# A change to a kernel

A Trainium2 kernel in raw Bass for eight cores. Each change is traced through the code before it is run; then its result is given, and at the end why.

## The inputs

From the reference program:

~~~python
D_MODEL = 1024
BATCH = 8
SEQ = 2048
DEPTH = 1
PLE_DIM = 256
D_FF = 2816
CONV_CH = 512
CONV_K = 3
SSM_WIDTH = 512
SSM_GROUP = 16
SSM_GROUPS = SSM_WIDTH // SSM_GROUP
SSM_STATE = 64
ALPHA = (2.0 * DEPTH) ** 0.25
BETA = (8.0 * DEPTH) ** -0.25
LN_EPS = 1e-5
IN_COLS = 3 * CONV_CH + SSM_WIDTH + 2 * D_MODEL
def setup_inputs(seed: int = 0) -> dict:
    key = jax.random.key(seed)
    ks = jax.random.split(key, 40)
    f32 = jnp.float32
    nrm = lambda k, shape, s: (jax.random.normal(k, shape, f32) * s)
    L = DEPTH
    def gain(k):
        return 1.0 + nrm(k, (L, D_MODEL), 0.01)
    def bias(k, n=D_MODEL):
        return nrm(k, (L, n), 0.01)
    n_idx = jnp.arange(SSM_STATE, dtype=f32)
    lam_re = -0.5 + nrm(ks[20], (L, SSM_GROUPS, SSM_STATE), 0.01)
    lam_im = math.pi * n_idx[None, None, :] + nrm(ks[21], (L, SSM_GROUPS, SSM_STATE), 0.01)
    log_step = jax.random.uniform(ks[22], (L, SSM_GROUPS), f32,
                                  math.log(0.001), math.log(0.1))
    return {
        "x": jax.random.normal(ks[0], (BATCH, SEQ, D_MODEL), f32),
        "p": jax.random.normal(ks[1], (DEPTH, BATCH, SEQ, PLE_DIM), f32),
        "ffn1_w_in": nrm(ks[2], (L, D_MODEL, 2 * D_FF), D_MODEL ** -0.5),
        "ffn1_w_out": nrm(ks[3], (L, D_FF, D_MODEL), BETA * D_FF ** -0.5),
        "ln1_g": gain(ks[4]),
        "ln1_b": bias(ks[5]),
        "mix_w_in": nrm(ks[6], (L, D_MODEL, IN_COLS), D_MODEL ** -0.5),
        "conv_w": nrm(ks[7], (L, CONV_K, CONV_CH), CONV_K ** -0.5),
        "conv_b": bias(ks[8], CONV_CH),
        "conv_w_out": nrm(ks[9], (L, CONV_CH, D_MODEL), BETA * CONV_CH ** -0.5),
        "ssm_lam_re": lam_re,
        "ssm_lam_im": lam_im,
        "ssm_log_step": log_step,
        "ssm_b_re": nrm(ks[23], (L, SSM_GROUPS, SSM_STATE, SSM_GROUP), (2.0 * SSM_GROUP) ** -0.5),
        "ssm_b_im": nrm(ks[24], (L, SSM_GROUPS, SSM_STATE, SSM_GROUP), (2.0 * SSM_GROUP) ** -0.5),
        "ssm_c_re": nrm(ks[25], (L, SSM_GROUPS, SSM_GROUP, SSM_STATE), (2.0 * SSM_STATE) ** -0.5),
        "ssm_c_im": nrm(ks[26], (L, SSM_GROUPS, SSM_GROUP, SSM_STATE), (2.0 * SSM_STATE) ** -0.5),
        "ssm_d": nrm(ks[27], (L, SSM_GROUPS, SSM_GROUP), 1.0),
        "ssm_w_glu": nrm(ks[28], (L, SSM_WIDTH, 2 * D_MODEL), BETA * SSM_WIDTH ** -0.5),
        "mix_w_out": nrm(ks[29], (L, D_MODEL, D_MODEL), BETA * D_MODEL ** -0.5),
        "ln2_g": gain(ks[10]),
        "ln2_b": bias(ks[11]),
        "ffn2_w_in": nrm(ks[12], (L, D_MODEL, 2 * D_FF), D_MODEL ** -0.5),
        "ffn2_w_out": nrm(ks[13], (L, D_FF, D_MODEL), BETA * D_FF ** -0.5),
        "ln3_g": gain(ks[14]),
        "ln3_b": bias(ks[15]),
        "ple_w_in": nrm(ks[16], (L, PLE_DIM, D_MODEL), BETA * PLE_DIM ** -0.5),
        "ple_w_gate": nrm(ks[17], (L, D_MODEL, D_MODEL), D_MODEL ** -0.5),
        "ln4_g": gain(ks[18]),
        "ln4_b": bias(ks[19]),
    }
~~~

## The kernel

This version passes the check below. Parts that the changes do not touch are left out, as marked.

~~~python
import math
from contextlib import ExitStack
import numpy as np
import concourse.bass as bass
import concourse.mybir as mybir
from concourse.bass_utils import run_bass_kernel_spmd
F32 = mybir.dt.float32
BF16 = mybir.dt.bfloat16
U8 = mybir.dt.uint8
AF = mybir.ActivationFunctionType
ALU = mybir.AluOpType
D = 1024
SEQ = 2048
DFF = 2816
NF = DFF // 128
NJ = NF // 2
PLE = 256
# ... lines 18 to 27 stand in the diff
KB = 1024
def chunk_of(k):
    return [i for i, (a, b) in enumerate(WCH) if a <= k < b][0]
def mixer_order():
    def cc(ct):
        return [("cc", ct, th) for th in range(2)]
    def cb(ct):
        return [("cb", ct, th) for th in range(2)]
    def gx(ft):
        return [("gx", ft, th) for th in range(2)]
    def gc(ft):
        return [("gc", ft, th) for th in range(2)]
    def su(a, b):
        return [("su", s) for s in range(a, b)]
    def half(th):
        return [("cc", 0, th), ("cc", 1, th)]
    out = half(0) + su(0, 4) + half(1) + su(4, 7) + cb(0) + su(7, 8) + [("ut", q) for q in range(4)]
    out += [("e", 0)] + cc(2) + cb(1) + gx(0) + [("e", 1)] + cc(3) + cb(2) + gx(1) + [("e", 2)] + cb(3) + [("e", 3)]
    out += gx(2) + gx(3) + gc(0) + gc(1) + gc(4) + gc(5) + gc(6) + gc(7) + [("y", 0), ("y", 1)] + gc(2)
    out += [("y", 2), ("y", 3)]
    out += gc(3) + [("st", kt) for kt in range(4)]
    for ft, th in MERGE:
# ... lines 50 to 67 stand in the diff
            if s > 0:
# ... lines 69 to 81 stand in the diff
        embed_at = {3: (0,), 4: (1,), 5: (2, 3), 6: (4,), 7: (5, 6)}
        for s in range(8):
            out.append(("o", m, 1, s))
            if s > 0:
# ... lines 86 to 92 stand in the diff
def banks_of_uses():
    out, last, seen, b = {}, {}, [0] * 8, 0
    for k in psum_order():
        n = 1 if k[0] in ONE_BANK or k[0] == "gc" and k[2] < PRE else 2
        if b + n > 8:
            b = 0
        out[k] = (b, seen[b], [p for p in {last[i]: 0 for i in range(b, b + n) if i in last}])
        seen[b] += 1
        last.update((i, k) for i in range(b, b + n))
        b = (b + n) % 8
    return out
BANKS = banks_of_uses()
def weight_order():
    out = []
    for m in range(2):
# ... lines 108 to 112 left out
        out += [(("cc", m, 0), c), (("su", m), a), (("cb", m), b), (("cc", m, 1), c)]
# ... lines 114 to 116 left out
        out += [(("pg", m, 0), c), (("pg", m, 1), b)]
# ... lines 118 to 122 left out
def last_use_of_weights(key):
# ... lines 124 to 127 left out
    if key[0] == "su":
        return ("su", key[1], 7)
# ... lines 130 to 135 left out
    return ("pg", key[1], 7)
LN_SEQ = [{"o": (k[1], 2 * k[-2]), "mo": (k[1], 1), "pe": (k[1], 3)}[k[0]] + (k[-1],)
          for k in psum_order() if k[0] in ("o", "mo", "pe")]
LN_N = {k: i for i, k in enumerate(LN_SEQ)}
def tile_no(m, ln, s):
    return LN_N[m, ln, s]
def build_program():
# ... lines 143 to 145 left out
        return nc.dram_tensor(name, list(shape), F32, kind="ExternalInput").ap()
# ... lines 147 to 150 left out
    wo_d = [din("ffn%d_w_out" % i, (128, NF, D)) for i in (1, 2)]
    lng_d = [din("ln%d_g" % i, (1, D)) for i in range(1, 5)]
    lnb_d = [din("ln%d_b" % i, (1, D)) for i in range(1, 5)]
# ... lines 154 to 167 left out
    OFF = {}
# ... lines 169 to 185 left out
    def misc(shape, dtype=F32):
        nonlocal mo
        n = 1
        for s in shape:
            n *= s
        v = view(mo, dtype, shape)
        mo = (mo + n * (4 if dtype == F32 else 2) + 63) // 64 * 64
        return v
# ... lines 194 to 197 left out
    H = view(R1o, BF16, [NF, 1024])
    WOUT = view(R2o, BF16, [NF, 1024])
    WS = [view(OFF["R3"] + 8 * KB * i, BF16, [4096]) for i in range(3)] + [view(R2o + 36 * KB, BF16, [4096])]
    WS8 = [w.rearrange("p (k c) -> p k c", k=8) for w in WS]
    TOEP = view(OFF["S5C"], BF16, [32, 128])
    PT = view(OFF["S5C"] + 8 * KB, BF16, [32, 2, 64])
    QB = view(OFF["S5C"] + 16 * KB, BF16, [16, 2, 128])
    CSP = view(OFF["S5C"], F32, [2, 16, 129])
    IDF = misc([128])
    IDB = misc([128], BF16)
    XBo = mo
    MASK4 = misc([512])
    PWR = misc([2, 16, 8])
    mo = max(mo, XBo + 4 * KB)
    XB = [view(XBo + 2 * KB * i, BF16, [1024]) for i in range(2)]
    CW = misc([4, 4])
    VH = misc([2, 4, 2])
    SC = misc([16, 2])
    RHO = misc([16])
    P128 = misc([2, 16])
    CT = misc([2, 16, 2])
    DSK = misc([32])
    LNS = [misc([6]) for _ in range(2)]
    HALFPI = misc([1])
    ZZ1o = mo
    SM = misc([22, 16])
    PW = misc([2, 16, 9])
    mo = ZZ1o + 4160
    TO = mo
    TMPA = [misc([512]) for _ in range(2)]
    EPS4 = misc([1])
# ... lines 229 to 234 stand in the diff
    QN = view(OFF["X"] + 16 * KB, F32, [16, 2, 128])
    PNB = view(OFF["X"] + 16 * KB, BF16, [16, 2, 128])
    TMASK = view(OFF["X"] + 24 * KB, F32, [2, 4, 128])
    TA = view(R2o, F32, [16, 128])
    (LR, LI, LS, DT, AA, TH, MAG, ZR, ZI, T1, T2, T3, T4,
     AR, DEN, WR, WI, ER, NI, IR, II) = [SM[:, i, :] for i in range(21)]
    CS = view(R1o, F32, [2, 16, 128])
    SU4 = view(R1o + 16 * KB, BF16, [32, 8, 16])
    UT = view(R1o + 24 * KB, BF16, [32, 128])
    V = view(R1o + 32 * KB, F32, [16, 2, 128])
    TR = [view(R1o + 48 * KB + 4 * KB * i, F32, [4, 2, 128]) for i in range(2)]
    SBF = view(R1o + 56 * KB, BF16, [16, 2, 128])
    CBZ = view(R1o + 64 * KB, BF16, [4, 1024])
# ... lines 248 to 256 left out
    HF = view(R1o, F32, [NF, 512])
    WPI, PTT = [H[:, 6:22, 128 * i:128 * i + 128].rearrange("p (k a) c -> p k a c", k=2) for i in range(2)]
    GB4 = [HF[:, 6:22, 64 * i:64 * i + 64] for i in (2, 3)]
    EEp = [view(ZZ1o, F32, [16, 64]), HF[:, 6:22, 256:320]]
# ... lines 261 to 263 left out
    PSALL = es.enter_context(nc.psum_tensor("psall", [128, 4096], F32))
    def bank(key, h=0):
        b = BANKS[key][0] + h
        return PSALL[:, 512 * b:512 * b + 512]
    def pair(key):
        b = BANKS[key][0]
        return PSALL[:, 512 * b:512 * b + 1024]
# ... lines 271 to 303 left out
    s_tm = sem("mixer_tmp")
    s_sbf = sem("sbf_done")
    s_silu = sem("silu_done")
    s_sig = sem("sigmoid_done")
    s_conv = sem("conv_done")
    s_z0 = sem("conv_first_term")
    def full(eng, key):
        eng.wait_ge(s_full, PSN[key] + 1)
    def free(ins, key):
        ins.then_inc(s_free[BANKS[key][0]], 1)
    def wait_freed(eng, key):
        eng.wait_ge(s_free[BANKS[key][0]], BANKS[key][1] + 1)
    x_v = x_d.rearrange("(m c s) d -> m c s d", m=2, s=8)
# ... lines 317 to 323 stand in the diff
        sp.wait_ge(s_pw, 1)
        sp.dma_start(out=cs_d, in_=CSP[:, :, :, 0:128]).then_inc(s_cs[0], 16)
        for m in range(2):
            for ln in range(3):
                if ln == 1:
                    if m == 0:
                        sp.wait_ge(s_cs[0], 16)
                    full(sp, ("o", m, 0, 7))
                    sp.dma_start(out=CS, in_=cs_d).then_inc(s_cs[1], 16)
                if ln == 1:
                    sp.wait_ge(s_tm, 16 * m + 4)
                elif ln == 2:
                    sp.wait_ge(s_y, tile_no(m, 1, 7) + 1)
                elif m == 1:
                    sp.wait_ge(s_y, tile_no(0, 2, 7) + 1)
                else:
                    sp.wait_ge(s_ptdv, 2)
                sp.dma_start(out=GB[:, 0, :], in_=lng_d[ln][0].partition_broadcast(128)).then_inc(s_gb, 16)
                sp.dma_start(out=GB[:, 1, :], in_=lnb_d[ln][0].partition_broadcast(128)).then_inc(s_gb, 16)
                if ln == 0:
                    if m == 0:
                        wait_freed(sp, ("tp", 3))
                    else:
                        full(sp, ("f", 1, 0, 8, 0))
                    for s in range(8):
                        if m == 1:
                            sp.wait_ge(s_out[s], 16)
                        sp.dma_start(out=X[:, s, :], in_=x_v[m, :, s, :]).then_inc(s_x[s], 16)
            for i, src in enumerate((lng_d[3], lnb_d[3])):
                full(sp, ("o", m, 1, 2 + i))
                sp.dma_start(out=GB4[i], in_=src[0].partition_broadcast(128).rearrange("p (a b) -> p a b", a=16)
                             ).then_inc(s_gb4, 16)
            for s in range(8):
                a = 0
                if m == 1 and s == 7:
                    a = 512
                    sp.wait_ge(s_last, 1)
                    sp.dma_start(out=o_v[m, :, s, 0:a], in_=X[:, s, 0:a]).then_inc(s_out[s], 16)
                sp.wait_ge(s_y, tile_no(m, 3, s) + 1)
                sp.dma_start(out=o_v[m, :, s, a:1024], in_=X[:, s, a:1024]).then_inc(s_out[s], 16)
        for s in range(8):
            sp.wait_ge(s_out[s], 32 if s < 7 else 48)
    def pool_program(pool):
        def load_f(m, st, j, halves=(0, 1)):
# ... lines 368 to 374 left out
        def load(key, src):
# ... lines 376 to 379 left out
            pool.dma_start(out=WS[i][:, 0:n], in_=src).then_inc(s_ws[i], 16)
# ... lines 381 to 383 left out
        def load_xt(m, th, a=0, b=512):
            pool.dma_start(out=XT[:, :, th * 512 + a:th * 512 + b],
                           in_=xt_d[m, th].rearrange("p (k c) -> p k c", k=8)[:, :, a:b]).then_inc(s_xt[th], 16)
        def rstd(m, ln, s):
            n = tile_no(m, ln, s)
# ... lines 389 to 392 left out
        for h, s_half in enumerate((s_xt[0], s_xt_k)):
# ... lines 394 to 405 left out
        for m in range(2):
            for st in range(2):
# ... lines 408 to 422 left out
                if st == 0:
                    load(("cc", m, 0), mcc_d[0])
                    load(("su", m), msu_d)
# ... lines 426 to 433 left out
                    pool.wait_ge(s_sbf, 4 * m + 4)
# ... lines 435 to 441 left out
            for hf in range(2):
                load(("pg", m, hf), pwg_d[hf])
            if m == 0:
                load_f(1, 0, 0)
            for _, ln, s in [k for k in LN_SEQ if k[0] == m and k[1] >= 2]:
                if ln == 2 and s == 0:
                    full(pool, ("o", m, 1, 0))
                    pool.dma_start(out=WPI, in_=pwi_d.rearrange("p (k a c) -> p k a c", k=2, a=8)).then_inc(s_wpi, 16)
                if ln == 2 and s == 1:
                    full(pool, ("o", m, 1, 1))
                    pool.dma_start(out=PTT, in_=pt_d[m].rearrange("p (k a c) -> p k a c", k=2, a=8)).then_inc(s_p, 16)
                if m == 0 and ln == 2 and s == 7:
                    full(pool, ("o", 0, 1, 7))
                    load_f(1, 0, 1)
                if m == 0 and ln == 3 and s == 3:
                    full(pool, ("pg", 0, 3))
                    load_xt(1, 0)
                if m == 0 and ln == 3 and s == 6:
                    full(pool, ("pg", 0, 6))
                    load_xt(1, 1, 0, 384)
                if m == 0 and ln == 3 and s == 7:
                    full(pool, ("pg", 0, 7))
# ... lines 464 to 466 left out
                rstd(m, ln, s)
    def pe_program(pe):
# ... lines 469 to 477 left out
        def transposes(m, ln, s):
            key = ("t", m, ln, s)
            pe.wait_ge(s_xb, 24 * m + 8 * (ln - 1) + s + 1)
            take(key)
            psb = bank(key).bitcast(BF16)
# ... lines 483 to 485 left out
        def ffn_unit(m, st, f, th):
# ... lines 487 to 497 left out
            for h in range(2):
                for k in range(8):
                    if (m, st, f, th, h, k) == (0, 0, 0, 0, 0, 4):
                        pe.wait_ge(s_xt_k, 16)
                    ins = pe.matmul(bank(key, h), lhsT=w[:, k, 128 * h:128 * h + 128], rhs=XT[:, k, th * 512:(th + 1) * 512],
                                    start=k == 0, stop=k == 7)
            ins.then_inc(s_full, 1)
        def ffn_out(m, st, s):
            key = ("o", m, st, s)
            take(key)
            for h in range(2):
                for k in range(NF):
# ... lines 510 to 513 left out
                    ins = pe.matmul(bank(key, h), lhsT=H[:, k, s * 128:(s + 1) * 128],
                                    rhs=WOUT[:, k, h * 512:(h + 1) * 512], start=k == 0, stop=k == NF - 1)
            ins.then_inc(s_full, 1)
        def tables_pt(q):
# ... lines 518 to 522 left out
            for i in range(8):
                gp, ri = 4 * q + i // 2, i % 2
                ins = pe.transpose(pair(("pt", q))[:, i * 128:(i + 1) * 128], PN[:, gp, ri, :], IDF)
            ins.then_inc(s_full, 1)
        def tables_tp(q):
# ... lines 528 to 530 left out
            for par in range(2):
                sl = slice(par * 64, (par + 1) * 64)
                for gpl in range(4):
                    gp = 4 * q + gpl
                    for ri in range(2):
                        ins = pe.matmul(bank(("tp", q), par)[:, gpl * 128:(gpl + 1) * 128], lhsT=PNB[sl, gp, ri, :],
                                        rhs=QB[sl, gp, ri, :], start=ri == 0, stop=ri == 1)
            ins.then_inc(s_full, 1)
        def mixer_use(m, key):
            kind, full_key = key[0], (key[0], m) + key[1:]
            b0 = bank(full_key, 0)
            b1 = bank(full_key, 1) if kind not in ONE_BANK and not (kind == "gc" and key[1] < PRE) else b0
            if kind == "su":
                s = key[1]
                w = WS8[weights(("su", m))]
# ... lines 546 to 550 left out
            elif kind == "cc":
# ... lines 552 to 557 left out
                for h in range(2):
                    c0 = 256 * h + (ct % 2) * 128
                    for k in range(8):
                        ins = pe.matmul(bank(full_key, h), lhsT=w[:, k, c0:c0 + 128],
# ... lines 562 to 569 left out
            elif kind == "ut":
                q = key[1]
                if q == 0:
                    for s in range(4, 8):
                        wait_freed(pe, ("su", m, s))
# ... lines 575 to 579 left out
            elif kind == "e":
# ... lines 581 to 583 left out
                for gpl in range(4):
                    for par in range(2):
                        g = 2 * (4 * q + gpl) + par
                        for ri in range(2):
                            c0 = gpl * 256 + ri * 128
                            ins = pe.matmul(pair(full_key)[par * 64:(par + 1) * 64, c0:c0 + 128],
                                            lhsT=PT[:, g, ri, :], rhs=UT[:, g, :], start=True, stop=True)
# ... lines 591 to 598 left out
            elif kind == "gc":
                ft, th = key[1:]
                hs = slice(th * 512, (th + 1) * 512)
                w = WS[weights(("gc", m, ft // 2))][:, 1536 * (ft % 2):1536 * (ft % 2) + 1536]
                wgc = w[:, 0:1024].rearrange("p (k c) -> p k c", k=8)
                wco = w[:, 1024:1536].rearrange("p (k c) -> p k c", k=4)
                if ft == 0 and th == 0:
                    for i in range(4):
                        wait_freed(pe, ("cb", m, 2 + i // 2, i % 2))
                take(full_key)
                if ft >= PRE:
                    for k in range(8):
                        pe.matmul(b0, lhsT=wgc[:, k, :], rhs=XT[:, k, hs], start=k == 0, stop=k == 7)
                for k in range(4):
# ... lines 613 to 630 stand in the diff
                take(full_key)
                psb = b0.bitcast(BF16)
                for t in range(8):
                    ins = pe.transpose(psb[:, t * 128:(t + 1) * 128], STM[:, t, kt * 128:(kt + 1) * 128], IDB)
            elif kind == "gs":
                ft, th = key[1:]
                hs = slice(th * 512, (th + 1) * 512)
                w = WS[weights(("gs", m, ft // 2))][:, 2048 * (ft % 2):2048 * (ft % 2) + 2048]
                wgs = w[:, 0:1024].rearrange("p (k c) -> p k c", k=8)
                wgb = w[:, 1536:2048].rearrange("p (k c) -> p k c", k=4)
                take(full_key)
                for k in range(8):
                    pe.matmul(b0, lhsT=wgs[:, k, :], rhs=XT[:, k, hs], start=k == 0, stop=k == 7)
                if (ft, th) == MERGE[0]:
# ... lines 645 to 648 left out
            else:
                ft, th = key[1:]
                hs = slice(th * 512, (th + 1) * 512)
# ... lines 652 to 657 left out
        def mix_out(m, s):
# ... lines 659 to 664 left out
            for h in range(2):
                for k in range(8):
                    ins = pe.matmul(bank(key, h), lhsT=MG[:, k, s * 128:(s + 1) * 128],
                                    rhs=WMO[:, k, h * 512:(h + 1) * 512], start=k == 0, stop=k == 7)
            ins.then_inc(s_full, 1)
        def gate(m, s):
            key = ("pg", m, s)
            sl = [weights(("pg", m, 0)), weights(("pg", m, 1))]
            wait_freed(pe, ("t", m, 3, s))
            take(key)
            for hf in range(2):
                for k in range(8):
                    ins = pe.matmul(bank(key, hf), lhsT=XT[:, k, s * 128:(s + 1) * 128],
                                    rhs=WS8[sl[hf]][:, k, :], start=k == 0, stop=k == 7)
            ins.then_inc(s_full, 1)
        def embed(m, s):
            key = ("pe", m, s)
            if s == 0:
                pe.wait_ge(s_p, 16 * (m + 1))
                pe.wait_ge(s_wpi, 16 * (m + 1))
            take(key)
            for hf in range(2):
                for kt in range(2):
                    ins = pe.matmul(bank(key, hf).rearrange("p (a c) -> p a c", a=4), lhsT=PTT[:, kt, s, :],
                                    rhs=WPI[:, kt, 4 * hf:4 * hf + 4, :], start=kt == 0, stop=kt == 1)
            ins.then_inc(s_full, 1)
        for key in psum_order():
# ... lines 692 to 704 left out
            elif kind == "pg":
                gate(*key[1:])
            elif kind == "pe":
                embed(*key[1:])
            else:
                mixer_use(key[1], (kind,) + key[2:])
    def act_program(act):
        def evac_t(m, ln, s):
            key = ("t", m, ln, s)
            full(act, key)
            free(act.activation(out=XT[:, :, s * 128:(s + 1) * 128],
                                in_=bank(key).bitcast(BF16).rearrange("p (a b) -> p a b", a=8), func=AF.Copy), key)
        def square(m, l, s, src_key):
            n = tile_no(m, l, s)
            if src_key is None:
                act.wait_ge(s_z4, 8 * m + s + 1)
            else:
                wait_freed(act, src_key)
            if s >= 2 and l in (0, 2):
                full(act, ("t", m, l + 1, s - 2))
            x, unused = X[:, s, :], JUNK if l == 1 else XB[s % 2]
            if l == 3:
                x, unused = x.rearrange("p (a b) -> p a b", a=16), EEp[s % 2]
            act.activation(out=unused, in_=x, func=AF.Square, accum_out=LNS[n % 2][:, 4:5]).then_inc(s_sq, 1)
        def cast(m, l, s):
            n = tile_no(m, l, s)
            act.wait_ge(s_y, n + 1)
            act.activation(out=XB[s % 2], in_=X[:, s, :], func=AF.Copy).then_inc(s_xb, 1)
        def tables_pt(q):
# ... lines 734 to 737 left out
            for i in range(4):
                gp = 4 * q + i
                ins = act.activation(out=PT[:, 2 * gp:2 * gp + 2, :, :],
                                     in_=pair(key)[:, i * 256:(i + 1) * 256].rearrange(
                                         "p (ri par n) -> p par ri n", ri=2, par=2), func=AF.Copy)
            free(ins, key)
        def tables_cast(i):
            if i < 2:
                act.wait_ge(s_ptdv, 2)
                act.activation(out=QB[:, 8 * i:8 * i + 8], in_=QN[:, 8 * i:8 * i + 8], func=AF.Copy).then_inc(s_ptan, 1)
            else:
                act.wait_ge(s_ptan, 4)
                for h in range(2):
# ... lines 751 to 757 stand in the diff
            if m == 0 and st == 0 and u == 2:
                act.wait_ge(s_v, 2)
                act.activation(out=MAG, in_=AA, func=AF.Exp)
                act.activation(out=RHO, in_=AA, func=AF.Exp, scale=8.0)
                act.activation(out=ER, in_=AA, func=AF.Exp, scale=-8.0)
                act.activation(out=ZI, in_=TH, func=AF.Sin, scale=1.0 / 32)
                act.activation(out=ZR, in_=TH, func=AF.Sin, scale=1.0 / 32, bias=HALFPI).then_inc(s_ptan, 1)
# ... lines 765 to 771 stand in the diff
        def mixer_use(m, key):
            kind, full_key = key[0], (key[0], m) + key[1:]
            b0 = bank(full_key, 0)
            b1 = bank(full_key, 1) if kind not in ONE_BANK and not (kind == "gc" and key[1] < PRE) else b0
            if kind == "su":
                full(act, full_key)
                free(act.activation(out=SU4[:, :, key[1], :], in_=b0.rearrange("p (g j) -> p g j", g=32),
                                    func=AF.Copy), full_key)
            elif kind == "cc":
                ct, th = key[1:]
                full(act, full_key)
                if ct >= 1:
                    wait_freed(act, ("cc", m, ct - 1, th))
# ... lines 785 to 801 left out
            elif kind == "ut":
                q = key[1]
                full(act, full_key)
                free(act.activation(out=UT[:, 8 * q:8 * q + 8, :].rearrange("p a b -> p (a b)"),
# ... lines 806 to 818 left out
            elif kind == "y":
                q = key[1]
                full(act, full_key)
                if q == 0:
                    act.wait_ge(s_sbf, 4 * m + 4)
                for par in range(2):
                    ins = act.activation(
                        out=STM[:, :, 128 * q:128 * q + 128].rearrange("p t (g two i) -> p two g t i", two=2, i=16)[:, par],
                        in_=bank(full_key, par).rearrange("p (g t i) -> p g t i", g=4, t=8),
# ... lines 828 to 834 left out
            elif kind == "gs":
# ... lines 836 to 839 left out
                free(act.activation(out=MT[u % 2], in_=pair(full_key).rearrange("p (a b) -> p a b", a=2),
                                    func=AF.Tanh, scale=0.5), full_key)
        def gate(m, s):
            key = ("pg", m, s)
            full(act, key)
            if s >= 2:
                act.wait_ge(s_z4, 8 * m + s - 1)
                act.wait_ge(s_sq, tile_no(m, 3, s - 2) + 1)
            free(act.activation(out=EEp[s % 2], in_=pair(key).rearrange("p (a b) -> p a b", a=16), func=AF.Sigmoid), key)
        act.wait_ge(s_const, 2)
        for key in psum_order():
            kind = key[0]
            if kind == "f":
                ffn_unit(*key[1:])
            elif kind == "pt":
                tables_pt(key[1])
            elif kind == "o":
                m, st, s = key[1:]
                square(m, 2 * st, s, key)
                if s == 0:
                    cast(m, 2 * st, 0)
            elif kind == "t":
                m, ln, s = key[1:]
                evac_t(m, ln, s)
                if ln == 2:
                    if s < 4:
# ... lines 866 to 876 stand in the diff
                    square(m, 1, s, key)
# ... lines 878 to 885 stand in the diff
    def dve_program(dve):
        nv = 0
        def chain(ins):
            nonlocal nv
            ins.then_inc(s_v, 1)
            nv += 1
            dve.wait_ge(s_v, nv)
        def tt(o, a, b, op):
            chain(dve.tensor_tensor(o, a, b, op))
        def ts(o, a, s1, s2, op0, op1=None):
            if s2 is None:
                chain(dve.tensor_scalar(o, a, s1, None, op0))
            else:
# ... lines 899 to 905 stand in the diff
            if l == 3:
                x = x.rearrange("p (a b) -> p a b", a=16)
            gain, t = (GB[:, 0, :], T_LN[l][s % 2]) if l < 3 else (GB4[0], x)
            if l == 0:
                dve.wait_ge(s_x[s], 16 * (m + 1))
            if src_key is not None:
                full(dve, src_key)
            ins = dve.scalar_tensor_tensor(out=x, in0=x, scalar=scal, in1=src, op0=ALU.mult,
                                           op1=ALU.add, accum_out=st[:, 0:1])
            if src_key is None:
                ins.then_inc(s_z4, 1)
                dve.wait_ge(s_z4, 8 * m + s + 1)
            else:
                free(ins, src_key)
                wait_freed(dve, src_key)
            ts(st[:, 1:2], st[:, 0:1], -1.0 / 1024, None, ALU.mult)
            chain(dve.scalar_tensor_tensor(out=st[:, 2:3], in0=st[:, 1:2], scalar=st[:, 1:2], in1=eps, op0=ALU.mult,
                                           op1=ALU.subtract))
            def variance():
# ... lines 925 to 938 stand in the diff
            dve.wait_ge(s_rstd, n + 1)
            x = X[:, s, :]
            if l == 3:
                x = x.rearrange("p (a b) -> p a b", a=16)
            bias, t = (GB[:, 1, :], T_LN[l][s % 2]) if l < 3 else (GB4[1], x)
            if (m, l, s) == (1, 3, 7):
                dve.scalar_tensor_tensor(out=x[:, 0:8], in0=t[:, 0:8], scalar=LNS[n % 2][:, 5:6], in1=bias[:, 0:8],
                                         op0=ALU.mult, op1=ALU.add).then_inc(s_last, 1)
                x, t, bias = x[:, 8:16], t[:, 8:16], bias[:, 8:16]
            dve.scalar_tensor_tensor(out=x, in0=t, scalar=LNS[n % 2][:, 5:6], in1=bias,
                                     op0=ALU.mult, op1=ALU.add).then_inc(s_y, 1)
        def prologue():
            dve.wait_ge(s_ptan, 1)
            tt(AA, LR, DT, ALU.mult)
            tt(TH, LI, DT, ALU.mult)
            yield
            dve.wait_ge(s_ptan, 2)
            def square(n):
                for _ in range(n):
                    tt(T1, ZR, ZR, ALU.mult)
                    tt(T2, ZI, ZI, ALU.mult)
                    tt(T3, ZR, ZI, ALU.mult)
                    tt(ZR, T1, T2, ALU.subtract)
                    ts(ZI, T3, 2.0, None, ALU.mult)
# ... lines 963 to 982 left out
            for _ in range(2):
                square(2)
                yield
            square(1)
# ... lines 987 to 989 left out
            yield
# ... lines 991 to 993 left out
            yield
            doubling(PW, 2, TA[:, :, 0:2])
            yield
            doubling(PW, 4, TA[:, :, 0:4])
            yield
            for k in range(8):
                cp(PWR[:, :, :, 7 - k], PW[:, :, :, k])
            yield
            square(2)
            yield
            square(1)
            unit_length()
            yield
# ... lines 1007 to 1011 left out
            yield
            for n in (2, 4, 8, 16):
                doubling(CSP, n, TA[:, :, 0:n])
                yield
            doubling(CSP, 32, TA[:, :, 0:32])
            yield
            doubling(CSP, 64, TA[:, :, 0:64])
            dve.tensor_copy(P128, CSP[:, :, :, 128]).then_inc(s_pw, 1)
            yield
# ... lines 1021 to 1028 left out
            yield
# ... lines 1030 to 1041 left out
            yield
            cmul(BBr, BBi, Bre, Bim, wide(WR), wide(WI), TAs, TAs)
            yield
            def v4(ap):
                return ap.rearrange("p g (s j) -> p g s j", s=8)
            def pw_b(pw, ri):
                return pw[:, ri, :, :].unsqueeze(3).broadcast_to([128, 16, 8, 16])
            def bc_b(x):
                return x.unsqueeze(2).broadcast_to([128, 16, 8, 16])
            PNr, PNi = v4(PN[:, :, 0, :]), v4(PN[:, :, 1, :])
            QNr, QNi = v4(QN[:, :, 0, :]), v4(QN[:, :, 1, :])
            TA4 = v4(TA)
            PWQ = PW[:, :, :, 1:9]
            tt(PNr, pw_b(PWR, 0), bc_b(BBr), ALU.mult)
            yield
            tt(TA4, pw_b(PWR, 1), bc_b(BBi), ALU.mult)
            yield
            tt(PNr, PNr, TA4, ALU.subtract)
            yield
            tt(PNi, pw_b(PWR, 0), bc_b(BBi), ALU.mult)
            yield
            tt(TA4, pw_b(PWR, 1), bc_b(BBr), ALU.mult)
# ... lines 1064 to 1069 stand in the diff
            yield
            tt(TA4, pw_b(PWQ, 1), bc_b(BBi), ALU.mult)
            yield
            tt(QNr, QNr, TA4, ALU.subtract)
            yield
            tt(QNi, pw_b(PWQ, 1), bc_b(BBr), ALU.mult)
            yield
            tt(TA4, pw_b(PWQ, 0), bc_b(BBi), ALU.mult)
            yield
            dve.scalar_tensor_tensor(out=QNi, in0=QNi, scalar=-1.0, in1=TA4, op0=ALU.mult,
                                     op1=ALU.subtract).then_inc(s_ptdv, 1)
        def tables_tp(q):
            key = ("tp", q)
            full(dve, key)
            msk = MASK4.rearrange("p (a b) -> p a b", a=4).unsqueeze(1).broadcast_to([128, 2, 4, 128])
            tt(TMASK, pair(key).rearrange("p (a b c) -> p a b c", a=2, b=4), msk, ALU.mult)
            for gpl in range(4):
                for par in range(2):
                    g = 2 * (4 * q + gpl) + par
                    ins = dve.scalar_tensor_tensor(out=TOEP[:, g, :], in0=IDF, scalar=DSK[:, g:g + 1],
                                                   in1=TMASK[:, par, gpl, :], op0=ALU.mult, op1=ALU.add)
            free(ins, key)
# ... lines 1092 to 1098 stand in the diff
            free(dve.tensor_tensor(H[:, f, th * 512:(th + 1) * 512], TMPA[u % 2], bank(key, 1), ALU.mult), key)
            if m == 0 and st == 0:
                next(steps, None)
                if u == PT_AFTER[0]:
                    assert next(steps, "end") == "end"
        def rotate_in(m, q):
            key = ("e", m, q)
            g4 = slice(4 * q, 4 * q + 4)
            cr = CS[:, 0, g4, :].unsqueeze(2).broadcast_to([128, 4, 2, 128])
            ci = CS[:, 1, g4, :].unsqueeze(2).broadcast_to([128, 4, 2, 128])
            e = pair(key).rearrange("p (g r b) -> p g r b", g=4, r=2)
            full(dve, key)
            if q == 0:
                dve.wait_ge(s_cs[1], 16 * (m + 1))
# ... lines 1113 to 1117 left out
            for gp in range(4 * q, 4 * q + 4):
                for ri in range(2):
                    ins = dve.tensor_tensor_scan(V[:, gp, ri, :], V[:, gp, ri, :], RHO[:, gp:gp + 1].broadcast_to([128, 128]),
                                                 SC[:, gp, ri:ri + 1], ALU.add, ALU.mult)
            chain(ins)
        def rotate_out(m, q):
            g4 = slice(4 * q, 4 * q + 4)
# ... lines 1125 to 1130 left out
            cp(SBF[:, g4, :, 0], SC[:, g4, :])
            tt(SBF[:, g4, 0, 1:128], t0[:, :, 0, :], t1[:, :, 1, :], ALU.subtract)
            dve.tensor_tensor(SBF[:, g4, 1, 1:128], t0[:, :, 1, :], t1[:, :, 0, :], ALU.add).then_inc(s_sbf, 1)
            dve.wait_ge(s_sbf, 4 * m + q + 1)
# ... lines 1135 to 1148 left out
        def mixer_use(m, key):
            kind, full_key = key[0], (key[0], m) + key[1:]
            b0 = bank(full_key, 0)
            b1 = bank(full_key, 1) if kind not in ONE_BANK and not (kind == "gc" and key[1] < PRE) else b0
# ... lines 1153 to 1184 left out
            elif kind == "st" and key[1] % 2 == 1:
                full(dve, full_key)
                if key[1] == 1:
                    full(dve, ("y", m, 3))
                free(dve.tensor_copy(ST_[:, key[1], :], b0.bitcast(BF16)), full_key)
            elif kind == "ga":
                ft, th = key[1:]
                t2, t3 = MT[MERGE_N[ft, th] % 2][:, 0, :], MT[MERGE_N[ft, th] % 2][:, 1, :]
                wait_freed(dve, ("gs", m, ft, th))
                full(dve, full_key)
                free(dve.scalar_tensor_tensor(out=t3, in0=t3, scalar=1.0, in1=b0, op0=ALU.add, op1=ALU.mult), full_key)
                wait_freed(dve, full_key)
                chain(dve.scalar_tensor_tensor(out=t2, in0=t2, scalar=1.0, in1=t3, op0=ALU.add, op1=ALU.mult))
                m1 = M1[ft][:, th * 512:(th + 1) * 512]
# ... lines 1199 to 1211 stand in the diff
        dve.memset(HALFPI, math.pi / 2)
        dve.memset(EPS4, 4 * EPS)
        dve.memset(EPS1, EPS)
# ... lines 1215 to 1220 stand in the diff
        for key in psum_order():
            kind = key[0]
            if kind == "f":
                ffn_unit(*key[1:])
            elif kind == "tp":
                tables_tp(key[1])
            elif kind == "o":
                m, st, s = key[1:]
                ln_sum(m, 2 * st, s, pair(key), key, 2 * ALPHA, EPS4)
                if behind is not None:
                    ln_out(*behind)
                behind = None
                ln_out(m, 2 * st, s)
# ... lines 1234 to 1244 stand in the diff
                    behind = None
            elif kind not in ("pt", "t", "pg"):
                mixer_use(key[1], (kind,) + key[2:])
    sp_program(nc.sync)
    pool_program(nc.gpsimd)
    pe_program(nc.tensor)
    act_program(nc.scalar)
    dve_program(nc.vector)
    es.close()
    return nc
_NC_CACHE = {}
def kernel(**inputs):
    if "nc" not in _NC_CACHE:
# ... lines 1258 to 1261 left out
    def rows(a):
# ... lines 1263 to 1269 left out
    for i in (1, 2):
        wi = rows(f["ffn%d_w_in" % i]).reshape(128, 8, 2, NJ, 2, 128)
        shared["ffn%d_w_in" % i] = flat(wi.transpose(3, 0, 4, 1, 2, 5), 2)
        shared["ffn%d_w_out" % i] = np.ascontiguousarray(rows(f["ffn%d_w_out" % i]))
    for i in range(1, 5):
        shared["ln%d_g" % i] = f["ln%d_g" % i].reshape(1, -1)
        shared["ln%d_b" % i] = f["ln%d_b" % i].reshape(1, -1)
    mwi, glu, cwo = rows(f["mix_w_in"]), rows(f["ssm_w_glu"]), rows(f["conv_w_out"])
# ... lines 1278 to 1285 left out
    shared["mix_w_out"] = np.ascontiguousarray(rows(f["mix_w_out"]))
    shared["ple_w_gate"] = flat(rows(f["ple_w_gate"]).reshape(128, 8, 2, 512).transpose(2, 0, 1, 3), 2)
    shared["ple_w_in"] = flat(rows(f["ple_w_in"]), 1)
# ... lines 1289 to 1296 left out
    for c in range(NCORES):
# ... lines 1298 to 1303 left out
        in_maps.append(d)
    res = run_bass_kernel_spmd(nc, in_maps, core_ids=list(range(NCORES)))
    return np.stack([np.asarray(r["out"], dtype=np.float32) for r in res.results], axis=0)
~~~

## The check

Each version is built for the chip and then run in the instruction-level simulator with its race detector on. The run must end, and the outputs must be finite and agree with the reference within bounds. A version can fail by a data race, a semaphore race, a deadlock, NaN or inf, wrong values, a read of memory that it has not written, or a refusal by the build. The simulator fills memory that was never written with NaN and refuses most reads of bytes that still belong to an earlier tile.

## Change 1, to the kernel above

~~~diff
--- before.py
+++ after.py
@@ -18,10 +18,11 @@
 ALPHA = 2.0 ** 0.25
 EPS = 1e-5
 NCORES = 8
-PT_AFTER = (31, 32, 33, 34)
+PT_AFTER = (32, 33, 34, 35)
 CAST_AFTER = (33, 34, 35)
-TP_AFTER = (36, 38, 40, 42)
+TP_AFTER = (37, 39, 41, 42)
 PRE = 4
+CAST_BEHIND = {0: 3, 1: 4, 2: 5, 4: 6, 5: 7}
 MERGE = [(ft, th) for ft in (2, 3, 0, 1, 4, 5, 6, 7) for th in range(2)]
 MERGE_N = {u: i for i, u in enumerate(MERGE)}
 WCH = [(0, 6), (6, 12), (12, 17), (17, 22)]
@@ -50,18 +51,21 @@
         out += [("gs", ft, th), ("ga", ft, th)]
     return out
 CCN = {k[1:]: i for i, k in enumerate([k for k in mixer_order() if k[0] == "cc"])}
-UNITS = [(f, th) for th in range(2) for f in range(4)] + [(f, th) for f in range(4, NF) for th in range(2)]
-UN = {u: i for i, u in enumerate(UNITS)}
+def units(m, st):
+    n = 4 if (m, st) == (0, 0) else 5
+    return [(f, th) for th in range(2) for f in range(n)] + [(f, th) for f in range(n, NF) for th in range(2)]
+UNITS = {(m, st): units(m, st) for m in range(2) for st in range(2)}
+UN = {(m, st) + u: i for m, st in UNITS for i, u in enumerate(UNITS[m, st])}
 def psum_order():
     out = []
     def unit(m, st, i):
-        out.append(("f", m, st) + UNITS[i])
+        out.append(("f", m, st) + UNITS[m, st][i])
         if m == 0 and st == 0 and i in PT_AFTER:
             out.append(("pt", PT_AFTER.index(i)))
         if m == 0 and st == 0 and i in TP_AFTER:
             out.append(("tp", TP_AFTER.index(i)))
     for m in range(2):
-        for i in range(len(UNITS)):
+        for i in range(2 * NF):
             unit(m, 0, i)
         for s in range(8):
             out.append(("o", m, 0, s))
@@ -69,13 +73,13 @@
                 out.append(("t", m, 1, s - 1))
         for k in mixer_order():
             out.append((k[0], m) + k[1:])
-            if k == ("su", 3):
+            if k == ("su", 1):
                 out.append(("t", m, 1, 7))
         for s in range(8):
             out.append(("mo", m, s))
             if 3 <= s < 7:
                 out.append(("t", m, 2, s - 3))
-        for i in range(len(UNITS)):
+        for i in range(2 * NF):
             unit(m, 1, i)
             if i < 4:
                 out.append(("t", m, 2, 4 + i))
@@ -86,7 +90,7 @@
                 out.append(("t", m, 3, s - 1))
             for e in embed_at.get(s, ()):
                 out += [("pg", m, e), ("pe", m, e)]
-        out += [("t", m, 3, 7), ("pg", m, 7), ("pe", m, 7)]
+        out[-1:] = [("t", m, 3, 7), ("pe", m, 6), ("pg", m, 7), ("pe", m, 7)]
     return out
 PSN = {k: i for i, k in enumerate(psum_order())}
 ONE_BANK = ("su", "cb", "ut", "st", "gx", "ga", "t")
@@ -229,6 +233,7 @@
     EPS1 = misc([1])
     EPS16 = misc([1])
     MHALF = misc([1])
+    ZEROS = misc([128], BF16)
     assert mo <= OFF["MISC"] + 16000
     GBs = view(OFF["GB"], F32, [6, 16, 16])
     PN = view(OFF["X"], F32, [16, 2, 128])
@@ -317,7 +322,7 @@
     o_v = out_d.rearrange("(m c s) d -> m c s d", m=2, s=8)
     def sp_program(sp):
         sp.dma_start(out=SM[:, 0:3, :].rearrange("p a b -> p (a b)"), in_=lam_d).then_inc(s_par, 16)
-        full(sp, ("f", 0, 0) + UNITS[3])
+        full(sp, ("f", 0, 0) + UNITS[0, 0][3])
         sp.dma_start(out=GBs[:, 0:4, :, :].rearrange("p a b c -> p (a b c)"), in_=bc_d).then_inc(s_bc, 16)
         sp.dma_start(out=DSK, in_=dsk_d).then_inc(s_bc, 16)
         sp.dma_start(out=CW.rearrange("p a b -> p (a b)"), in_=cw_d).then_inc(s_bc, 16)
@@ -613,18 +618,22 @@
                     ins = pe.matmul(b1, lhsT=wco[:, k, :], rhs=CBZ[:, k, hs], start=k == 0, stop=k == 3)
             elif kind == "y":
                 q = key[1]
-                pe.wait_ge(s_sbf, 4 * m + q + 1)
                 take(full_key)
                 for par in range(2):
-                    sl = slice(par * 64, (par + 1) * 64)
+                    pe.matmul(bank(full_key, par).rearrange("p (a b) -> p a b", a=4), lhsT=ZEROS, rhs=TOEP[:, 0:4, :],
+                              start=True, stop=False)
                     for gpl in range(4):
-                        gp = 4 * q + gpl
-                        g = 2 * gp + par
-                        o = bank(full_key, par)[:, gpl * 128:(gpl + 1) * 128]
-                        pe.matmul(o, lhsT=UT[:, g, :], rhs=TOEP[:, g, :], start=True, stop=False)
-                        for ri in range(2):
-                            ins = pe.matmul(o, lhsT=SBF[sl, gp, ri, :], rhs=QB[sl, gp, ri, :],
-                                            start=False, stop=ri == 1)
+                        g = 2 * (4 * q + gpl) + par
+                        pe.matmul(bank(full_key, par)[:, gpl * 128:(gpl + 1) * 128], lhsT=UT[:, g, :],
+                                  rhs=TOEP[:, g, :], start=False, stop=False)
+                pe.wait_ge(s_sbf, 4 * m + q + 1)
+                for gpl in range(4):
+                    gp = 4 * q + gpl
+                    for ri in range(2):
+                        for par in range(2):
+                            sl = slice(par * 64, (par + 1) * 64)
+                            ins = pe.matmul(bank(full_key, par)[:, gpl * 128:(gpl + 1) * 128], lhsT=SBF[sl, gp, ri, :],
+                                            rhs=QB[sl, gp, ri, :], start=False, stop=gpl == 3 and ri == 1)
             elif kind == "st":
                 kt = key[1]
                 wait_freed(pe, ("y", m, kt))
@@ -751,7 +760,7 @@
                     ins = act.activation(out=PNB[:, 8 * h:8 * h + 8], in_=PN[:, 8 * h:8 * h + 8], func=AF.Copy)
                 ins.then_inc(s_ptan, 1)
         def ffn_unit(m, st, f, th):
-            u = UN[f, th]
+            u = UN[m, st, f, th]
             if m == 0 and st == 0 and u == 1:
                 act.wait_ge(s_par, 16)
                 act.activation(out=DT, in_=LS, func=AF.Exp).then_inc(s_ptan, 1)
@@ -765,7 +774,7 @@
             key = ("f", m, st, f, th)
             full(act, key)
             if u >= 2:
-                wait_freed(act, ("f", m, st) + UNITS[u - 2])
+                wait_freed(act, ("f", m, st) + UNITS[m, st][u - 2])
             act.activation(out=TMPA[u % 2], in_=bank(key, 0), func=AF.Silu).then_inc(s_silu, 1)
             if m == 0 and st == 0 and u in CAST_AFTER:
                 tables_cast(CAST_AFTER.index(u))
@@ -866,11 +875,10 @@
                         square(m, 1, s + 3, ("mo", m, s + 3))
                     if s < 6:
                         cast(m, 1, s + 2)
-                elif s < 7:
+                elif s < (2 if ln == 3 else 7):
                     cast(m, ln - 1, s + 1)
-                elif ln == 3:
-                    square(m, 3, 5, None)
-                    square(m, 3, 6, None)
+                elif ln == 3 and s == 7:
+                    gate(m, 6)
             elif kind == "mo":
                 m, s = key[1:]
                 if s < 3 or s == 7:
@@ -878,8 +886,12 @@
                 if s in (1, 2):
                     cast(m, 1, s - 1)
             elif kind == "pg":
-                gate(*key[1:])
-            elif kind == "pe" and key[2] not in (5, 6):
+                m, s = key[1:]
+                if s != 6:
+                    gate(m, s)
+                if s in CAST_BEHIND:
+                    cast(m, 2, CAST_BEHIND[s])
+            elif kind == "pe":
                 square(key[1], 3, key[2], None)
             elif kind != "tp":
                 mixer_use(key[1], (kind,) + key[2:])
@@ -899,7 +911,7 @@
                 chain(dve.tensor_scalar(o, a, s1, s2, op0, op1))
         def cp(o, a):
             chain(dve.tensor_copy(o, a))
-        def ln_sum(m, l, s, src, src_key, scal, eps):
+        def ln_sum(m, l, s, src, src_key, scal, eps, before=None):
             n = tile_no(m, l, s)
             st = LNS[n % 2]
             x = X[:, s, :]
@@ -925,14 +937,16 @@
                 dve.wait_ge(s_sq, n + 1)
                 dve.scalar_tensor_tensor(out=st[:, 3:4], in0=st[:, 4:5], scalar=1.0 / 1024, in1=st[:, 2:3],
                                          op0=ALU.mult, op1=ALU.subtract).then_inc(s_var, 1)
-            if l == 3:
+            if before is not None:
+                ln_out(*before)
+            if l in (1, 3):
                 variance()
             if s == 0 and l < 3:
                 dve.wait_ge(s_gb, 32 * (3 * m + l + 1))
             elif s == 0:
                 dve.wait_ge(s_gb4, 32 * (m + 1))
             chain(dve.scalar_tensor_tensor(out=t, in0=x, scalar=st[:, 1:2], in1=gain, op0=ALU.add, op1=ALU.mult))
-            if l < 3:
+            if l in (0, 2):
                 variance()
         def ln_out(m, l, s):
             n = tile_no(m, l, s)
@@ -1064,6 +1078,7 @@
             yield
             dve.tensor_tensor(PNi, PNi, TA4, ALU.add).then_inc(s_ptdv, 1)
             dve.wait_ge(s_ptdv, 1)
+            yield
             cmul(BBr, BBi, Cre, Cim, wide(IR), wide(II), TAs, TAs)
             yield
             tt(QNr, pw_b(PWQ, 0), bc_b(BBr), ALU.mult)
@@ -1092,7 +1107,7 @@
             wait_freed(dve, key)
         steps = prologue()
         def ffn_unit(m, st, f, th):
-            u = UN[f, th]
+            u = UN[m, st, f, th]
             key = ("f", m, st, f, th)
             full(dve, key)
             dve.wait_ge(s_silu, (2 * m + st) * 44 + 8 * (m + st) + u + 1)
@@ -1199,13 +1214,13 @@
                 wait_freed(dve, ("gc", m, ft, th))
                 dve.scalar_tensor_tensor(out=MG[:, ft, th * 512:(th + 1) * 512], in0=m1, scalar=2.0, in1=t2,
                                          op0=ALU.mult, op1=ALU.add).then_inc(s_tm, 1)
-        def embed(m, s):
+        def embed(m, s, before):
             key = ("pe", m, s)
             full(dve, key)
             wait_freed(dve, ("pg", m, s))
             free(dve.tensor_tensor(EEp[s % 2], pair(key).rearrange("p (a b) -> p a b", a=16), EEp[s % 2], ALU.mult), key)
             wait_freed(dve, key)
-            ln_sum(m, 3, s, EEp[s % 2], None, ALPHA, EPS1)
+            ln_sum(m, 3, s, EEp[s % 2], None, ALPHA, EPS1, before)
         behind = None
         dve.memset(IDF, 1.0)
         dve.memset(MASK4, 1.0)
@@ -1215,6 +1230,7 @@
         dve.memset(EPS16, 16 * EPS)
         dve.memset(MHALF, -0.5)
         dve.memset(VH, 0.0)
+        dve.memset(ZEROS, 0.0)
         dve.memset(SC, 0.0).then_inc(s_const, 1)
         dve.wait_ge(s_idf, 2)
         dve.tensor_copy(IDB, IDF).then_inc(s_const, 1)
@@ -1234,11 +1250,9 @@
             elif kind in ("mo", "pe"):
                 m, s = key[1:]
                 if kind == "mo":
-                    ln_sum(m, 1, s, pair(key), key, 4 * ALPHA, EPS16)
+                    ln_sum(m, 1, s, pair(key), key, 4 * ALPHA, EPS16, behind)
                 else:
-                    embed(m, s)
-                if behind is not None:
-                    ln_out(*behind)
+                    embed(m, s, behind)
                 behind = (m, 1 if kind == "mo" else 3, s)
                 if s == 7:
                     ln_out(*behind)
~~~

### Trace

1. The diff, hunk by hunk.
- Constants: `PT_AFTER` and three `TP_AFTER` entries move one unit later; `CAST_BEHIND` is new.
- `UNITS`/`UN` become per (m, st): 4 leading f for (0,0), 5 elsewhere.
- `psum_order`: `("t", m, 1, 7)` follows `su 1`; the tail becomes pg6, t7, pe6, pg7, pe7. `BANKS` and `PSN` are recomputed from it.
- `ZEROS`: 128 bf16 in the misc area, with a memset.
- PE `y`: a zero matmul opens each bank, and the `s_sbf` wait moves down.
- ACT: layer-2 casts move behind gates; `gate(m, 6)` moves to t7; squares (3,5) and (3,6) move to pe5 and pe6.
- DVE: `ln_out(*before)` moves inside `ln_sum`; `variance()` moves earlier for l=1; the prologue gains a `yield`.

2. Space for `ZEROS`. IDF 512 + IDB 256 = 768; the XB overlay reaches 4864. CW, VH, SC, RHO, P128, CT, DSK, LNS and HALFPI add 64+64+128+64+128+256+128+128+64 = 1024, giving 5888. +4160 = 10048; TMPA to 14144; four one-element tiles to 14400; `ZEROS` to 14656. The limit is 16000, and unless the omitted lines allocate more, 1344 bytes remain.

3. Unit order. With n=5 the order is f0..f4 at th 0 (indices 0-4), f0..f4 at th 1 (5-9), then f5 th 0. The length stays 44, so `s_silu, (2 * m + st) * 44 + 8 * (m + st) + u + 1` keeps its base. `wait_freed(act, ("f", m, st) + UNITS[m, st][u - 2])` names the true TMPA predecessor. Could th 1 start before t(2,7)? t(2,4+i) follows units 0-3 and the first th 1 unit is index 5. Weights j=0,1,2 must now coexist. WS has three slots outside WOUT, and f6 (j=3) comes only after f1 th 1 has released j=0. The loader's exact lines are left out.

4. Prologue pacing. Before, 32 `next` calls and then the assertion at u=31; now 33 calls and one more yield, so the assertion keeps its margin. QNi, the `s_ptdv` 2 increment, now comes at u=32, that is f16, th 0, weight pair j=8. Whether Pool waits on `s_ptdv` before it loads j=8 stands in left-out lines; nothing printed shows such a cycle.

5. Table order. ACT goes unit 32, pt0, unit 33 with cast 0, pt1, unit 34 with cast 1, pt2, unit 35 with cast 2, pt3. pt0 still precedes the first QB write. PNB overlays QN, and `act.wait_ge(s_ptan, 4)` sits before that cast. TMASK is written by tp0 after unit 37, and its bank needs PE products of PNB. pt3 reads PN, which cast 2 also only reads. This order holds.

6. `y`, written bits. Per bank, `start=True, stop=False` with `ZEROS` covers 4×128 = 512 fp32, one whole 2 KiB bank. It clears the bits and writes zero; TOEP blocks 0-3 are finite, so 0·TOEP is 0. All 4 UT products and 8 SBF products then use `start=False` and add. The Trainium skill's PSUM page says the first matmul of a group must clear, that clearing covers the whole bank, and that `last_mm` has no effect on hardware. Stopping only at `gpl == 3 and ri == 1` closes one group per bank. The last `ins` is par 1; the TensorE page says matmuls complete in program order, so par 0 is also done by then.

7. `y`, row tiles. par 0 uses partitions 0-63 into bank h=0, par 1 uses 64-127 into bank h=1. The interleave sets different row tiles on different banks. No bank gets SBF products from both tiles, so the row-tile collision does not arise.

8. `y`, moved wait. Which order protects TOEP, UT and ZEROS before `s_sbf`? DVE's `free(ins, key)` in `tables_tp` follows the TOEP writes; every bank is reused long before y0, and `take` waits on the previous frees. ZEROS is written before the first DVE unit, so those frees cover it too. UT is read by all four `e` uses, which precede y0 on PE. SBF is still read behind `pe.wait_ge(s_sbf, 4 * m + q + 1)`. Each operand has its order.

9. Layer-2 casts. ACT: o0 cast 0; t0 cast 1; t1 cast 2; pg0 cast 3; pg1 cast 4; pg2 cast 5; pg4 cast 6; pg5 cast 7. PE needs them at t3 (after o4), t4 (o5), t5 (o6), t6 (o7) and t7 (after pg6): each cast comes earlier in ACT order. Buffer XB[0]: square (2,4) waits for full t2, then cast 4 writes. XB[1] at square (2,7) waits for t5. s=2 waits for t0. No pending transpose source is overwritten.
 Could cast 4 block? It needs `s_y` of (2,4); DVE at o4 first does ln_out(3,0), whose square was issued at pe0. The wait is met.

10. The tail. ACT: pg5 gate, cast 7; square (3,5); nothing at pg6; t7 evac; gate 6; square (3,6); gate 7; square (3,7). gate 6 waits for `s_z4` 8m+5 and square (3,4), both from pe4. gate 7 waits for 8m+6, from pe5. DVE pe6 waits for pg6 freed, after t7, and t7 needs only cast 7 and banks. pg6+t7+pe6+pg7 take 7 banks plus at most 1 lost at the wrap, so no cycle forms. `s_sq` still rises in `LN_SEQ` order: o7, pe5, pe6, pe7.

11. Moved `ln_out`. At mo3 DVE does the sum, ln_out(1,2), then variance(1,3). The last needs square (1,3), made at t(2,0); that needs cast (1,0), made at mo1 after y(1,0). ACT then casts (1,2), already released by ln_out. At mo1 and mo7 the same order works. ln_out(n-1) reads LNS of the other parity and T_LN of the other parity, so delaying the new gain write hurts nothing. `s_y` stays in n order, and `behind` is None at mo0 and pe0.

12. XT reloads. At s=6 Pool waits for full pg 6, then loads columns 512-895; pg4-6 have been read and t7 writes 896-1023. t(1,7) after su 1 writes the same last chunk before the second half of cc. The regions are disjoint.

13. Weighing. No printed line leads to a failure. The riskiest new access is the early TOEP read in `y`, closed by the tp frees that bank takes require. What is left is unseen: Pool's load order around units 32 and f4. The forecast is that the version passes.

Verdict before the run: it passes the check (chance of passing: 78 in 100).

### Result

The version passed the check. It also gave the right result on a Trainium2 chip.

## Why change 1 passed

A near version failed with a data race:

~~~text
PsumBankConflict: PSUM bank conflict (core 0): PE WRITE(psall) and the earlier PE WRITE(psall) both use PSUM bank 2, partitions 0-31, and nothing orders them: the earlier instruction is PE instruction #1745 and engine PE is only synchronized with PE instructions through #1708. PSUM collision: two Tensor Engine matmuls from different row tiles (stationary operands at SBUF partitions 0 and 64, tiling mode 64x128) write the same PSUM bank quadrant (partitions 0-127 and 0-127) without ordering. The PE array runs different row tiles of one tiling mode concurrently; on trn2 this is NRT error 1004 (PSUM_COLLISION) at 4 or more fp32 columns per matmul and silently wrong sums at 1-2 columns.
[cut]
~~~

From that version to this one (the hunks that bear on the fault; 2 others are left out):

~~~diff
--- before.py
+++ after.py
@@ -618,18 +619,20 @@
             elif kind == "y":
                 q = key[1]
+                take(full_key)
+                for par in range(2):
+                    pe.matmul(bank(full_key, par).rearrange("p (a b) -> p a b", a=4), lhsT=ZEROS, rhs=TOEP[:, 0:4, :],
+                              start=True, stop=False)
+                    for gpl in range(4):
+                        g = 2 * (4 * q + gpl) + par
+                        pe.matmul(bank(full_key, par)[:, gpl * 128:(gpl + 1) * 128], lhsT=UT[:, g, :],
+                                  rhs=TOEP[:, g, :], start=False, stop=False)
                 pe.wait_ge(s_sbf, 4 * m + q + 1)
-                take(full_key)
-                rows = [slice(0, 64), slice(64, 128)]
                 for gpl in range(4):
                     gp = 4 * q + gpl
-                    o = [bank(full_key, par)[:, gpl * 128:(gpl + 1) * 128] for par in range(2)]
-                    for i in range(2):
-                        for par in range(2):
-                            g, sl = 2 * gp + par, rows[i ^ par]
-                            pe.matmul(o[par], lhsT=UT[sl, g, :], rhs=TOEP[sl, g, :], start=i == 0, stop=False)
                     for ri in range(2):
                         for par in range(2):
-                            ins = pe.matmul(o[par], lhsT=SBF[rows[par], gp, ri, :], rhs=QB[rows[par], gp, ri, :],
-                                            start=False, stop=ri == 1)
+                            sl = slice(par * 64, (par + 1) * 64)
+                            ins = pe.matmul(bank(full_key, par)[:, gpl * 128:(gpl + 1) * 128], lhsT=SBF[sl, gp, ri, :],
+                                            rhs=QB[sl, gp, ri, :], start=False, stop=gpl == 3 and ri == 1)
             elif kind == "st":
                 kt = key[1]
~~~

The easiest place to break was PSUM in the `y` use. In this version the `ZEROS` and `UT[:, g, :]` products take all 128 rows. Only the SBF products use half the rows, and `sl = slice(par * 64, (par + 1) * 64)` is tied to `bank(full_key, par)`: rows 0-63 write only the first bank, rows 64-127 only the second.

The near version also split the UT products. `rows[i ^ par]` sends both rows 0-63 and rows 64-127 into the same `o[par]` (in that order for `par` 0, the reverse for `par` 1), with no wait between. The message reports this: two PE writes to bank 2, stationary operands at partitions 0 and 64, mode 64x128, unordered. It names no source lines; the pair is likely the `i == 0` and `i == 1` products of one `par`. The deciding rule, in the message and on the skill page on PSUM, is that different row tiles of one mode may not write one bank quadrant at the same time. The near version on a chip: not run.

With all UT products moved ahead of the SBF ones, a `start=True` per block would clear the bits of earlier blocks. One full-bank `ZEROS` product with `start=True` opens each bank, and everything after it uses `start=False`. This version was right on the chip.

The trace in hindsight. The forecast was right. Step 7 decided it: each bank receives half-row products (the SBF ones) from one row tile only. The near version kept its SBF products that way too, but its split UT products put both row tiles into each bank. Step 6 closed the second risk, the written bits: one clear, then 4 UT and 8 SBF products per bank.

Step 7 did not discuss a 128-row product followed by a 64-row one in the same bank; the message limits its rule to tiles of one mode, and the chip run gave the right result. Step 4's "now comes at u=32" rests on the count of yields in `prologue`. Step 3's weight slots and step 8's `take` rest on unprinted lines. The pass settles the doubt in step 13 about Pool's load order in the simulator, and the chip run agrees.

To carry over. When matmuls are split by contraction rows or reordered to interleave, list for each PSUM bank which row tiles write it and which product carries the one `start=True`. Two row tiles of one mode in the same bank and quadrant need an order between them, and a second `start=True` clears the bits of the whole bank in the quadrants it writes.
